# A change to a kernel

A Trainium2 kernel in raw Bass. Each change is traced through the code before it is run; then its result is given, and at the end why.

## The inputs

From the reference program:

~~~python
D_MODEL = 2048
BATCH = 1
SEQ = 256
DEPTH = 1
DEC_BATCH = 8
DEC_SEQ = 4
PAST_LEN = 2048
PAGE_SIZE = 128
CONV_WIDTH = D_MODEL // 2
CONV_K = 3
POOL_WIDTH = D_MODEL // 2
POOL_WINDOWS = (2, 4, 8, 16)
N_POOL_GROUPS = 4
POOL_GROUP = POOL_WIDTH // N_POOL_GROUPS
POOL_STATE = 15
CHUNK = 128
GMLP_WIDTH = D_MODEL // 2
GMLP_HEAD = 128
GMLP_HEADS = GMLP_WIDTH // GMLP_HEAD
N_BRANCH = 3
IN_COLS = 3 * CONV_WIDTH + POOL_WIDTH + 2 * GMLP_WIDTH + N_BRANCH * D_MODEL
N_GROUPS_MOE = 4
EXP_PER_GROUP = 4
N_EXPERTS = N_GROUPS_MOE * EXP_PER_GROUP
TOP_K = 2
D_FF_EXPERT = D_MODEL // 4
EPS = 1e-6
kernel_name = 'hybrid_conv_pool_gmlp_hmoe_step'
_drawn_inputs = setup_inputs
def setup_inputs(seed: int = 0) -> dict:
    key = jax.random.key(seed)
    ks = jax.random.split(key, 32)
    f32 = jnp.float32
    def nrm(k, shape, scale=1.0):
        return jax.random.normal(k, shape, f32) * scale
    D = D_MODEL
    return {
        'x_prompt': nrm(ks[0], (BATCH, SEQ, D)),
        'x_sample': nrm(ks[1], (DEC_BATCH, DEC_SEQ, D)),
        'c_prompt': nrm(ks[2], (BATCH, D)),
        'c_sample': nrm(ks[3], (DEC_BATCH, D)),
        'state_conv': nrm(ks[4], (DEPTH, DEC_BATCH, CONV_K - 1, CONV_WIDTH)),
        'state_pool': nrm(ks[5], (DEPTH, DEC_BATCH, POOL_STATE, POOL_WIDTH)),
        'w_ada': nrm(ks[6], (DEPTH, D, 6 * D), 0.2 * D ** -0.5),
        'b_ada': nrm(ks[7], (DEPTH, 6 * D), 0.01),
        'g_norm1': 1.0 + nrm(ks[8], (DEPTH, D), 0.05),
        'w_in': nrm(ks[9], (DEPTH, D, IN_COLS), D ** -0.5),
        'conv_w': nrm(ks[10], (DEPTH, CONV_K, CONV_WIDTH), CONV_K ** -0.5),
        'pool_w': nrm(ks[11], (DEPTH, N_POOL_GROUPS, POOL_GROUP, POOL_GROUP), POOL_GROUP ** -0.5),
        'pool_scale': 1.0 + nrm(ks[12], (DEPTH, POOL_WIDTH), 0.1),
        'g_v': 1.0 + nrm(ks[13], (DEPTH, GMLP_WIDTH), 0.05),
        'w_s': nrm(ks[14], (DEPTH, GMLP_HEADS, CHUNK, CHUNK), CHUNK ** -0.5),
        'b_s': 1.0 + nrm(ks[15], (DEPTH, GMLP_HEADS, CHUNK), 0.1),
        'w_br': nrm(ks[16], (DEPTH, N_BRANCH, CONV_WIDTH, D), CONV_WIDTH ** -0.5),
        'w_o': nrm(ks[17], (DEPTH, D, D), D ** -0.5),
        'g_norm2': 1.0 + nrm(ks[18], (DEPTH, D), 0.05),
        'w_rg': nrm(ks[19], (DEPTH, D, N_GROUPS_MOE), D ** -0.5),
        'b_rg': nrm(ks[20], (DEPTH, N_GROUPS_MOE), 0.01),
        'w_re': nrm(ks[21], (DEPTH, D, N_EXPERTS), D ** -0.5),
        'b_re': nrm(ks[22], (DEPTH, N_EXPERTS), 0.01),
        'w_gate': nrm(ks[23], (DEPTH, N_EXPERTS, D, D_FF_EXPERT), D ** -0.5),
        'w_up': nrm(ks[24], (DEPTH, N_EXPERTS, D, D_FF_EXPERT), D ** -0.5),
        'w_down': nrm(ks[25], (DEPTH, N_EXPERTS, D_FF_EXPERT, D), D_FF_EXPERT ** -0.5),
        'g_final': 1.0 + nrm(ks[26], (D,), 0.05),
    }
def setup_inputs(seed=0):
    import zlib
    import numpy as np
    out = dict(_drawn_inputs(seed))
    spreads = {}
    factors = {'b_ada': 2.971,
     'pool_scale': 4.403,
     'b_s': 4.389,
     'g_norm2': 4.323,
     'b_rg': 8.0,
     'b_re': 8.0}
    for name, (base, spread) in spreads.items():
        noise = np.random.default_rng([zlib.crc32(name.encode()), seed]).standard_normal(out[name].shape)
        drawn = base * np.exp(spread * noise) if base else spread * noise
        out[name] = __import__('jax').numpy.asarray(drawn.astype(out[name].dtype))
    for name, factor in factors.items():
        out[name] = (out[name] * factor).astype(out[name].dtype)
    return out
~~~

## The kernel

This version passes the check below. Parts that the changes do not touch are left out, as marked.

~~~python
from contextlib import ExitStack
import concourse.bass as bass
from concourse import mybir
from concourse.bass import ds
F32 = mybir.dt.float32
F32R = mybir.dt.float32r
I32 = mybir.dt.int32
ALU = mybir.AluOpType
ACT = mybir.ActivationFunctionType
AX_X = mybir.AxisListType.X
P = 128
D = 2048
KT = D // P
# ... lines 14 to 16 left out
T = TP + TS
# ... lines 18 to 20 left out
WT = W // P
NPAR = 4
PST = 15
HALF = 8
NSPL = 3
NE, EPG, NG = 16, 4, 4
NR = NG + NE
FF = D // 4
FT = FF // P
CAP = 64
# ... lines 31 to 36 stand in the diff
KB = 1024
SQ_BEFORE = 5
ADA1_BLOCKS = 8
ADA_CHUNKS = 4
# ... lines 41 to 56 left out
class Tally:
# ... lines 58 to 61 left out
    def loop_from(self, n, reg, per):
        self.at, self.reg, self.per, self.k = n, reg, per, 0
# ... lines 64 to 76 left out
def build(nc, x_in, c_in, conv_in, pool_in, par_in, inv_in, w_ada, w_mix, w_gt, w_br, w_o, pool_w, w_s, b_s,
          w_r, b_r, w_gate, w_up, w_down, y_out, conv_out, pool_out, v_out):
    ctx = ExitStack()
    with ctx:
# ... lines 81 to 96 left out
        BANK_OF = (5, 6, 7, 4, 0, 2, 3, 5, 6, 7, 4, 5)
# ... lines 98 to 107 left out
        dring = [at(f"dring{k}", 8 * KB * k, [P, D]) for k in range(12)]
# ... lines 109 to 129 left out
        x1, = region(o_y, o_p, ("x1", [P, KT, T], F32))
        h2, = region(o_y + 2 * KT * T * 4, o_p, ("h2", [P, KT, T], F32))
        thi, tlo = region(o_h, o_y, ("thi", [P, 2, D], F32R), ("tlo", [P, 2, D], F32R))
        sq4, = region(o_h, o_y, ("sq4", [P, KT, T], F32))
        o_x1 = o_y + KT * T * 4
        third, ylo, oh3, prompt_rows, sample_rows = region(
# ... lines 136 to 144 left out
        wr, mod, par, ident, ones, tri, iota, sel, sel2, w4, br, valid, lg, mk, cb, rk, sc, rnd, cbg, wS = region(
            o_p, o_end, *lasting)
        sg = at("sg", o_p, [P, FF])
        hidT = at("hidT", o_p, [P, FT, 2 * CAP])
# ... lines 149 to 152 left out
        sT = [sT0, sT1]
# ... lines 154 to 156 left out
        a1, a2, v_var, v_rs, v_t = region(
# ... lines 158 to 166 left out
        oh, yhi = region(o_q, o_end, ("oh", [P, 3, EPG * CAP], F32R), ("yhi", [P, D], F32R))
        early = [at("early0", o_x1 + size([P, D]), [P, 4, 512]), at("early1", o_q + size([P, 3, EPG * CAP]), [P, 4, 512])]
        bank_g = ctx.enter_context(nc.psum_tensor("bank_g", [P, 4, 512], F32))
        bank_y = ctx.enter_context(nc.psum_tensor("bank_y", [P, 4, 512], F32))
        bank = [bank_g[:, k, :] for k in range(4)] + [bank_y[:, k, :] for k in range(4)]
        R_VAR, R_STD, R_RS, R_TMP, R_MAX, R_EQ, R_FIRST, R_ONE = 0, 1, 2, 3, 4, 9, 29, 34
        R_LEFT, R_MAX2, R_FIRST2, R_ONE2, R_GRP, R_ARG, R_EXP, R_W1, R_W2, R_DEN = 54, 70, 74, 78, 94, 98, 106, 114, 118, 122
        def sem(name):
            return ctx.enter_context(nc.semaphore(name))
        x_loaded, c_loaded, par_loaded, mixpar_loaded, x1_loaded = (
            sem(n) for n in ("x_loaded", "c_loaded", "par_loaded", "mixpar_loaded", "x1_loaded"))
        slot_loaded = [sem(f"slot_loaded{k}") for k in range(12)]
# ... lines 179 to 192 left out
        sums_done, pool_mm, vtr_done, mix_mm = (sem(n) for n in ("sums_done", "pool_mm", "vtr_done", "mix_mm"))
        logit_sums, logits_done, htr_done, rank_done = (sem(n) for n in ("logit_sums", "logits_done", "htr_done", "rank_done"))
        gath_done, tr_done, st_done, scat_done, moe_used = (
            sem(n) for n in ("gath_done", "tr_done", "st_done", "scat_done", "moe_used"))
        sq_ready, std_ready, part_ready, hh_ready, hi_ready = (
            sem(n) for n in ("sq_ready", "std_ready", "part_ready", "hh_ready", "hi_ready"))
# ... lines 199 to 202 left out
        xg_a, gu_saved, sg_ready, st_ready, yhi_ready = (
            sem(n) for n in ("xg_a", "gu_saved", "sg_ready", "st_ready", "yhi_ready"))
        dch, var_ready, mod_ready, h_ready, hl_ready, lo_ready, rs_ready = (
            sem(n) for n in ("dch", "var_ready", "mod_ready", "h_ready", "hl_ready", "lo_ready", "rs_ready"))
        vn_ready, vtok_d, yc_ready, merged_ready, ml_ready, x1_ready, tlo_ready, sq15_ready = (
            sem(n) for n in ("vn_ready", "vtok_d", "yc_ready", "merged_ready", "ml_ready", "x1_ready", "tlo_ready", "sq15_ready"))
        exp_in, mk_ready, rounds_ready, oh_ready, gc_ready, xg_d, hid_ready, ylo_ready, acc_ready, round_ready, y_ready = (
            sem(n) for n in ("exp_in", "mk_ready", "rounds_ready", "oh_ready", "gc_ready", "xg_d", "hid_ready",
                             "ylo_ready", "acc_ready", "round_ready", "y_ready"))
        hidt_ready, ws_ready, pads_ready = sem("hidt_ready"), sem("ws_ready"), sem("pads_ready")
        sums4_ready, diag_ready, gf_ready, last_rs = (sem(n) for n in ("sums4_ready", "diag_ready", "gf_ready", "last_rs"))
# ... lines 214 to 217 left out
        pch, consts, masked, ya_ready, d_ready, ybs_ready, ycs_ready, sqs_ready, hs_ready, yp_ready = (
            sem(n) for n in ("pch", "consts", "masked", "ya_ready", "d_ready", "ybs_ready", "ycs_ready", "sqs_ready",
                             "hs_ready", "yp_ready"))
        def first_unit(u):
            h, t = u // FIRST, u % FIRST
            src = first_raw[:, u] if u < NSPL else mixw[t // 2][:, HALF * (t % 2):HALF * (t % 2 + 1), :]
# ... lines 224 to 252 left out
        def _(sp):
# ... lines 254 to 260 left out
            for k in range(8):
                sp.dma_start(ring8[k][:], ada_src(slice(4 * (k // 4), 4 * (k // 4) + 1), k % 4))\
                    .then_inc(slot_loaded[k], 16)
            def first_load(u):
                src, loaded, _, _, _ = first_unit(u)
# ... lines 266 to 270 left out
                sp.dma_start(src, w_mix[t, :, HALF * h:HALF * (h + 1), :]).then_inc(loaded, 16)
            for u in range(NSPL):
                first_load(u)
            for k in range(8):
                sp.wait_ge(ada_used, k + 1)
                blk = 1 + 4 * (k // 4)
                sp.dma_start(ring8[k][:], ada_src(slice(blk, blk + 1), k % 4)).then_inc(slot_loaded[k], 16)
            def ada_late(n, j):
# ... lines 279 to 281 left out
                elif j < 2:
                    sp.wait_ge(sums_done, 1)
# ... lines 284 to 322 left out
            def ada_load(i, a):
                sp.wait_ge(ada_used, i * SET_CHUNKS + (ADA1_USED + a - 1))
                j, h = a // 2, a % 2
                for b in range(2):
                    src = w_ada[ds(i * 2 + (ADA1_BLOCKS + b), 1), j:j + 1, :, 2 * h:2 * h + 2, :]
# ... lines 328 to 363 left out
            def pair_load(n, c, by=3):
                k = (c + by) % 12
                e = ds(n * 2 + c % 2, 1)
                if c < GU_CHUNKS:
                    sp.dma_start(ring8[k][:], gate_up(n, c)).then_inc(slot_loaded[k], 16)
# ... lines 369 to 374 stand in the diff
                pair_load(0, c)
            sp.wait_ge(merged_ready, KT + 1)
            sp.dma_start(x1[:], x_in).then_inc(x1_loaded, 16)
            sp.wait_ge(ml_ready, 4)
            for c in (3, 4):
                pair_load(0, c)
            for s in range(3):
                wo_load(1, s)
            pair_load(0, 5)
            sp.dma_start(early[0][:], gate_up(0, 12)).then_inc(early_loaded[0], 16)
            with sp.Fori(2, 5) as v:
# ... lines 386 to 388 left out
            for f in range(13, KT):
                sp.wait_ge(lo_ready, WO_BASE + 2 * f + 2)
                pair_load(0, 9 + f % 3)
            sp.wait_ge(w_used, ALL_HALVES + NSPL)
            for c in (6, 7, 8):
                pair_load(0, c)
            sp.wait_ge(mk_ready, 1)
            sp.dma_start(early[1][:], gate_up(0, 13)).then_inc(early_loaded[1], 16)
            for c in range(14, PAIR_CHUNKS):
                sp.wait_ge(moe_used, c + 1 - 14)
                pair_load(0, c, 1)
# ... lines 400 to 422 stand in the diff
            sp.wait_ge(v_stored, 16)
            for k in range(2):
                sp.wait_ge(pst_stored[k], 16 * WT // 2)
        @block.gpsimd
        def _(gp):
# ... lines 428 to 457 left out
            for f in range(WT):
# ... lines 459 to 476 left out
                gp.tensor_tensor(yl, bg, yh.bitcast(F32), ALU.subtract).then_inc(ya_ready, 1)
# ... lines 478 to 490 left out
                src, src_s, bufs = pp[:], ps_[:], [pa, pb_]
                for k in range(n):
# ... lines 493 to 498 left out
                    src, src_s = dst, dst_s
# ... lines 500 to 505 left out
                gp.tensor_tensor(p_s, mean_s[:, :, 16:20], ps_[:, :, 16:20], ALU.subtract).then_inc(d_ready, 1)
# ... lines 507 to 512 left out
            for f in range(WT):
# ... lines 514 to 517 left out
                gp.tensor_tensor(ysp[:, 4 * f + 2, :], proj[:, 4 * f + 2, :],
                                 ysp[:, 4 * f + 3, :].bitcast(F32), ALU.subtract).then_inc(ybs_ready, 1)
            gp.wait_ge(v_stored, 16)
            gp.wait_ge(vtr_done, 6)
            for f in range(WT):
# ... lines 523 to 525 left out
                gp.tensor_tensor(ysp[:, 5 * WT + f, :], proj[:, 5 * WT + f, :],
                                 ysp[:, 4 * WT + f, :].bitcast(F32), ALU.subtract).then_inc(ycs_ready, 1)
# ... lines 528 to 542 left out
            for f in range(KT):
                gp.wait_ge(x1_ready, 3 + f + 1)
                gp.tensor_tensor(h2[:, f, TP:T].rearrange("p (b l) -> p b l", l=NL), x1[:, f, TP:T].rearrange("p (b l) -> p b l", l=NL),
                                 a2[:, f, 1:NSEQ].unsqueeze(2).broadcast_to([P, NB, NL]), ALU.mult).then_inc(xa_sample, 1)
                if f < KT - 1:
                    chain.link(gp.tensor_tensor(sqt[:] if f else sqs[:], x1[:, f, :], x1[:, f, :], ALU.mult))
                    if f:
                        last = gp.tensor_tensor(sqs[:], sqs[:], sqt[:], ALU.add)
                        chain.link(last) if f < KT - 2 else last.then_inc(sqs_ready, 1)
            for q in range(BATCHES):
                gp.wait_ge(sq_ready, SQ_BEFORE + q + 1)
# ... lines 554 to 563 stand in the diff
            act.sem_inc(sig_ready, 3)
            for s in from_one["scalar"]:
                act.sem_inc(s, 1)
            def split_hi(unit):
                src, loaded, value, u, b = unit
                act.wait_ge(loaded, value)
                act.wait_ge(w_used, u + 1)
                act.activation(wh[:, b], src, ACT.Copy).then_inc(hi_ready, 1)
            def root(n):
                act.wait_ge(var_ready, n)
                act.activation(v_rs[:], v_var[:], ACT.Sqrt).then_inc(std_ready, 1)
            def save_part(n, used=None):
                act.wait_ge(ada_used, n * 4 + 4 if used is None else used)
                act.wait_ge(ada_sel, n + 1)
                act.activation(part[:], bank[6][:], ACT.Copy).then_inc(part_ready, 1)
# ... lines 579 to 585 left out
            for q in range(4):
                act.activation(sq1[:, 4 * q:4 * q + 4, :], xa[:, 4 * q:4 * q + 4, :], ACT.Square).then_inc(sq_ready, 1)
            root(1)
            def h_heads(q):
                modulate(xa, a1, SH1, q, q + 1)
                act.wait_ge(hp_ready, q + 1)
                act.activation(hh[:, 4 * q:4 * q + 4, :], xa[:, 4 * q:4 * q + 4, :], ACT.Copy).then_inc(hh_ready, 1)
            def first_of(u):
                return first_unit(u) if u < 2 * FIRST else mix_unit(FIRST_IT, u - 2 * FIRST)
            def save_first(t):
                act.wait_ge(w_used, t + 1 + NSPL)
                act.activation(partial[:, t, :], bank[t % MIX_RING][:, 0:T], ACT.Copy).then_inc(first_saved, 1)
# ... lines 598 to 624 left out
            def mix_step(it, s, unit):
                split_hi(unit(it, 2 * s + 3))
                act.wait_ge(w_used, it * 12 + (2 * s + 2 + NSPL))
                act.activation(proj[:, ds(it * MIX_RING + s, 1), :].rearrange("p a t -> p (a t)"),
                               bank[s][:, 0:T], ACT.Copy).then_inc(tile_saved, 1)
# ... lines 630 to 639 left out
            for s in range(MIX_RING):
                mix_step(MIX_IT - 1, s, mix_then_gates)
                if s == 0:
                    for f in range(WT):
                        act.wait_ge(pool_mm, f + 1)
                        act.activation(proj[:, 4 * f + 2, :], bank[6 + f % 2][:, 0:T], ACT.Copy,
                                       scale=par[:, C_PS + f:C_PS + f + 1]).then_inc(yb_ready, 1)
# ... lines 647 to 650 left out
                    act.activation(vsq[:], proj[:, 4 * WT:5 * WT, :], ACT.Square).then_inc(sq_ready, 1)
# ... lines 652 to 655 left out
            def merged_heads(q):
                act.wait_ge(merged_ready, 4 * q + 4 + 1)
                act.activation(mh[:, 4 * q:4 * q + 4, :], merged[:, 4 * q:4 * q + 4, :], ACT.Copy).then_inc(mh_ready, 1)
# ... lines 659 to 680 left out
            act.activation(v_rs[:, TP:T].rearrange("p (b l) -> p b l", l=NL),
                           bank[3][:, 1:NSEQ].unsqueeze(2).broadcast_to([P, NB, NL]), ACT.Copy).then_inc(shx_ready, 1)
            for f in range(KT):
# ... lines 684 to 687 left out
                act.activation(h2[:, f, 0:TP], x1[:, f, 0:TP], ACT.Copy, scale=a2[:, f, 0:1]).then_inc(xa_prompt, 1)
# ... lines 689 to 695 left out
            act.activation(lgp[:], bank[4][:, 0:T], ACT.Copy).then_inc(lgp_ready, 1)
            act.wait_ge(var_ready, 3)
            act.activation(rt[:, :, R_STD:R_STD + 1], rt[:, :, R_VAR:R_VAR + 1], ACT.Sqrt).then_inc(std_ready, 1)
            def take(u):
# ... lines 700 to 703 left out
                if t_ == 2:
                    last = act.activation(third[0:2 * TS, 512 * q:512 * q + 512], b[0:2 * TS, :], ACT.Copy, scale=r[0:2 * TS, :])
                else:
                    last = act.activation(thi[:, t_, 512 * q:512 * q + 512], b, ACT.Copy, scale=r)
                last.then_inc(thi_ready, 1)
# ... lines 709 to 715 stand in the diff
                    act.wait_ge(gath_done, i * 8 + (2 * q + 1) + 1)
                    act.activation(xg[:, 4 * q:4 * q + 2, :], bank[7 if first and q == 0 else 2].rearrange("p (a n) -> p a n", a=2), ACT.Copy)\
                        .then_inc(xg_a, 1)
                    if first and q == 0:
                        act.wait_ge(exp_in, 1)
                        act.activation(rt[:, :, R_EXP:R_EXP + 8], rt[:, :, R_ARG:R_ARG + 8], ACT.Exp).then_inc(exp_ready, 1)
                    if first and q == 1:
                        for u in (9, 10, 11):
                            take(u)
                for p in range(2):
                    m1 = i * 2 + (p + 1)
                    act.wait_ge(moe_used, m1 * PAIR_CHUNKS - (PAIR_CHUNKS - GU_CHUNKS))
                    act.activation(sg[:], bank[0][:], ACT.Silu).then_inc(sg_ready, 1)
                    act.wait_ge(st_done, m1 + 1)
# ... lines 730 to 754 stand in the diff
            dve.sem_inc(x1_ready, 3)
            dve.sem_inc(ylo_ready, 4)
            dve.sem_inc(acc_ready, BATCHES)
            for s in from_one["vector"]:
                dve.sem_inc(s, 1)
            def tt(out, a, b, op):
                return dve.tensor_tensor(out, a, b, op)
            def split_lo(unit):
                src, _, _, u, b = unit
                dve.wait_ge(hi_ready, u + 1)
                tt(wl[:, b], src, wh[:, b].bitcast(F32), ALU.subtract).then_inc(lo_ready, 1)
# ... lines 766 to 799 left out
            dve.wait_ge(sums_done, 1)
# ... lines 801 to 803 left out
            def h_quarter(q):
# ... lines 805 to 810 left out
                tt(hl[:, sl, :], xa[:, sl, :], hh[:, sl, :].bitcast(F32), ALU.subtract).then_inc(hl_ready, 1)
# ... lines 812 to 839 left out
            for s in range(MIX_RING):
                for k in (2 * s + 3, 2 * s + 4):
                    split_lo(mix_then_gates(MIX_IT - 1, k))
                if s == 1:
                    dve.wait_ge(sums_done, 2)
# ... lines 845 to 863 left out
            def merged_rests(q):
                dve.wait_ge(mh_ready, q + 1)
                sl = slice(4 * q, 4 * q + 4)
                tt(ml[:, sl, :], merged[:, sl, :], mh[:, sl, :].bitcast(F32), ALU.subtract).then_inc(ml_ready, 1)
# ... lines 868 to 909 left out
            for f in range(KT):
# ... lines 911 to 914 left out
                if f < 4:
                    dve.wait_ge(sh_hi, f + 1)
                    to = third[96:96 + NSEQ, 512 * f:512 * f + 512]
                    tt(to, bank[4 + f][96:96 + NSEQ, :], to.bitcast(F32), ALU.subtract).then_inc(sh_lo, 1)
                if f == 4:
                    dve.wait_ge(shl_done, 1)
                    tt(shl[:], bank[3][:, T:T + 96].rearrange("p (t e) -> p t e", e=32)[:, :, 0:NR],
                       br[:].unsqueeze(1).broadcast_to([P, 3, NR]), ALU.add).then_inc(shl_ready, 1)
            dve.wait_ge(x1_ready, 3 + KT)
            tt(lgp[:], x1[:, KT - 1, :], x1[:, KT - 1, :], ALU.mult).then_inc(sq15_ready, 1)
# ... lines 925 to 945 left out
            def rest(u):
# ... lines 947 to 951 left out
                dve.scalar_tensor_tensor(to, bank[BANK_OF[u]][rows, :], rt[rows, t_, R_RS:R_RS + 1], head.bitcast(F32),
                                         ALU.mult, ALU.subtract).then_inc(tlo_ready, 1)
# ... lines 954 to 967 left out
            tt(by4(mk[:]), by4(col(R_EQ, NE)), each4(col(R_GRP, NG), NG), ALU.mult).then_inc(mk_ready, 1)
            chain.link(tt(col(R_ARG, NG), lg[:, :, 0:NG], wide(col(R_MAX), NG), ALU.subtract))
            tt(col(R_ARG + NG, NG), col(R_MAX2, NG), col(R_MAX + 1, NG), ALU.subtract).then_inc(exp_in, 1)
# ... lines 971 to 979 left out
            def weigh(four):
                dve.tensor_copy(cbg[:], cb[:, :, four]).then_inc(cbg_ready, 1)
            def one_hot(four):
                tt(oh[:].rearrange("p t (e c) -> p t e c", e=EPG),
                   iota[:].unsqueeze(1).unsqueeze(1).broadcast_to([P, 3, EPG, CAP]),
                   rk[:, :, four].unsqueeze(3).broadcast_to([P, 3, EPG, CAP]), ALU.is_equal).then_inc(oh_ready, 1)
            one_hot(slice(0, EPG))
            dve.tensor_scalar(rk[:, :, NE:NE + EPG], rk[:, :, 0:EPG], -float(CAP), None, ALU.add)
            rest(2)
            rest(3)
            rest(4)
            def count_rounds():
                dve.tensor_scalar(sc[:, 0, 1:6], iota[:, 0:5], float(CAP), None, ALU.mult)
# ... lines 993 to 1000 stand in the diff
                chain.link(dve.tensor_scalar(col(R_W1, NG), col(R_EXP + NG, NG), 1.0, None, ALU.add))
                chain.link(tt(col(R_W1, NG), col(R_W1, NG), wide(col(R_DEN), NG), ALU.mult))
                chain.link(dve.reciprocal(col(R_W1, NG), col(R_W1, NG)))
                chain.link(tt(col(R_W2, NG), col(R_W1, NG), col(R_EXP + NG, NG), ALU.mult))
                chain.link(tt(best, best, each4(col(R_W1, NG), NG), ALU.mult))
                chain.link(tt(second, second, each4(col(R_W2, NG), NG), ALU.mult))
                chain.link(tt(best, best, second, ALU.add))
# ... lines 1008 to 1017 stand in the diff
                tt(four_seqs(scaled[:]), four_seqs(b[:, :, TP:T]),
                   mod[:, GT2 + 4 * q:GT2 + 4 * q + 4, 1:NSEQ].unsqueeze(3).broadcast_to([P, 4, NB, NL]), ALU.mult)\
                    .then_inc(dch, 1)
                for k in range(4):
                    f = 4 * q + k
                    dve.scalar_tensor_tensor(x1[:, f, 0:TP], b[:, k, 0:TP], mod[:, GT2 + f, 0:1], x1[:, f, 0:TP],
# ... lines 1024 to 1030 stand in the diff
                save_gather(0)
                if first:
                    for u in (5, 6):
                        rest(u)
                    count_rounds()
                    combine()
                    rest(7)
                    rest(8)
                for p in range(2):
                    m1 = i * 2 + (p + 1)
                    total = i * (2 * BATCHES) + p * BATCHES
                    idle = first and p == 0
                    for q in range(3):
                        if p == 0:
                            save_gather(q + 1)
                        if idle and q == 0:
# ... lines 1047 to 1053 stand in the diff
                    for h in range(2):
                        c = T + 2 * p + h
# ... lines 1056 to 1093 stand in the diff
            dve.tensor_scalar(lc(0), bank_g[:, 1, 0:3], 1.0 / (32 * D), EPS, ALU.mult, ALU.add).then_inc(var_ready, 1)
            dve.wait_ge(std_ready, 4)
            chain.link(dve.reciprocal(lc(6), lc(3)))
            chain.link(dve.scalar_tensor_tensor(lc(9), lc(6), -0.5, lc(6), ALU.mult, ALU.mult))
            chain.link(tt(lc(9), lc(9), lc(0), ALU.mult))
# ... lines 1099 to 1109 stand in the diff
            pe.sem_inc(scat_done, BATCHES)
            for s in from_one["tensor"]:
                pe.sem_inc(s, 1)
            mm = pe.matmul
            def sums(src, n, b, q_of):
                for f in range(n):
                    if f % q_of == 0:
                        sums.quarter += 1
                        pe.wait_ge(sq_ready, sums.quarter)
                    last = mm(bank[b][:, 0:T], ones[:], src[:, f, :], start=f == 0, stop=f == n - 1)
                last.then_inc(sums_done, 1)
# ... lines 1121 to 1234 left out
            for h in range(WT):
# ... lines 1236 to 1242 left out
                mm(b[:, TP:T], vtok[0:TS, 2, P * h:P * h + P], bd[:, h, :], start=True, stop=True).then_inc(mix_mm, 1)
# ... lines 1244 to 1246 left out
            def branch(ot, n):
                pe.wait_ge([ya_ready, ybs_ready, ycs_ready][n], [WT, 2 * WT, 2 * WT][n])
                first = ysp[:, 0:4 * WT, :].rearrange("p (f k) t -> p k f t", k=4)
# ... lines 1250 to 1277 left out
            def shifts():
                pe.wait_ge(merged_ready, KT + 1)
                for f in range(KT):
                    c = f % 4
                    last = mm(bank[3][32 * c:32 * c + 32, 0:NSEQ], wr[:, f, :], mod[:, SH2 + f, :], start=f < 4, stop=f >= KT - 4,
                              tile_position=(0, 32 * c))
# ... lines 1284 to 1296 left out
                                  start=True, stop=True, **({} if n == P else {"tile_position": (0, n * d)}))
                return last
            def logits(q):
                for c in range(4):
# ... lines 1301 to 1303 left out
                    mm(bank[4][32 * c:32 * c + 32, 0:T], wr[:, f, :], h2[:, f, :], start=q == 0, stop=q == 3 and c > 0,
                       tile_position=(0, 32 * c))
            for f in range(KT):
# ... lines 1307 to 1314 left out
                if f == 0:
                    pe.wait_ge(shx_ready, 1)
                    by_token(v_rs, T, NR, bank[3]).then_inc(shl_done, 1)
# ... lines 1318 to 1323 left out
            def turn(units):
                for u in units:
# ... lines 1326 to 1328 left out
                    before = [v for v in range(u) if BANK_OF[v] == BANK_OF[u]]
# ... lines 1330 to 1338 left out
                                      start=True, stop=True, **({} if n == P else {"tile_position": (0, TS * d)}))
# ... lines 1340 to 1343 left out
            mm(bank[4][0:32, 0:T], sumrow[:], sqs[:], start=False, stop=False, tile_position=(0, 0))
            pe.wait_ge(sq15_ready, 1)
            mm(bank[4][0:32, 0:T], sumrow[:], lgp[:], start=False, stop=True, tile_position=(0, 0)).then_inc(logit_sums, 1)
# ... lines 1347 to 1352 left out
            marks = mk[:].rearrange("p t e -> p (t e)")
            mm(bank[1][:, 0:3 * NE], tri[:], marks, start=True, stop=False)
            mm(bank[1][:, NE:3 * NE].rearrange("p (t e) -> p t e", e=NE), ones[:],
               mk[:, 0:1, :].broadcast_to([P, 2, NE]), start=False, stop=False)
# ... lines 1357 to 1368 stand in the diff
                    piece_read((2, 6, 7, 10)[q])
                if q:
                    pe.wait_ge(xg_a, i * 4 + q)
                    pe.wait_ge(xg_d, i * 4 + q)
                else:
                    pe.wait_ge(st_ready, i * 2 + 1)
                    pe.wait_ge(ws_ready, i * 2 + 1)
                def to(d):
                    return bank[((7, 4) if first and q == 0 else (2, 3))[d // 2]][:, 256 * (d % 2):256 * (d % 2) + 256], P * (4 * q + d)
                for d in range(4):
                    out, f0 = to(d)
                    if first and q == 0 and d == 2:
# ... lines 1381 to 1388 left out
                for d in range(4):
                    out, f0 = to(d)
# ... lines 1391 to 1393 left out
            def chunk_wait(m, c, by=3):
                k = (c + by) % 12
                pe.wait_ge(slot_loaded[k], m * 32 + (16 * (c // 12 + 1) + slot_uses(k)))
                return k
            def early_chunks():
                for h in range(2):
                    pe.wait_ge(early_loaded[h], 16)
                    pe.sem_inc(slot_loaded[1 + h], 16)
                return early
            def third_rows(i):
                pe.wait_ge(oh_ready, i + 1)
                pe.wait_ge(hid_ready, i * 2 + 1)
                for t_ in range(3):
# ... lines 1407 to 1413 stand in the diff
                    piece_read(4)
                for p in range(2):
                    m = i * 2 + p
                    total = i * (2 * BATCHES) + p * BATCHES
                    idle = first and p == 0
                    slots = [slice(CAP * (2 * p + h), CAP * (2 * p + h) + CAP) for h in range(2)]
                    pe.wait_ge(hid_ready, m + 1)
                    for c in range(4):
                        for b in range(2):
                            if idle and 4 * c + 2 * b == 12:
                                held = early_chunks()
                            else:
                                held = [ring8[chunk_wait(m, 4 * c + 2 * b + h, 1 if idle and c == 3 else 3)] for h in range(2)]
                            for k in range(4):
# ... lines 1428 to 1430 left out
                                done = [mm(bank[b][CAP * h:CAP * h + CAP, :], xg[:, kt, slots[h]], held[h][:, k, :],
                                           start=kt == 0, stop=kt == KT - 1, tile_position=(0, CAP * h)) for h in range(2)]
                            for last in done:
                                last.then_inc(moe_used, 1)
                        if idle and c == 1:
                            turn((9, 10, 11))
                        if p == 0 and c < 3:
                            gather(i, c + 1, first)
# ... lines 1439 to 1445 stand in the diff
                    pair = slice(2 * CAP * p, 2 * CAP * (p + 1))
                    for t_, (c0, n) in enumerate(TT):
                        mm(bank[3][:, c0:c0 + n], oh[:, t_, pair].bitcast(F32), ident[:, 0:n], start=True, stop=True)
                    for t_ in range(3):
# ... lines 1450 to 1462 stand in the diff
                            done = [mm(bank_y[CAP * h:CAP * h + CAP, b, :], hidT[:, c, CAP * h:CAP * h + CAP],
                                       held[h][:, 512 * b:512 * b + 512], start=c == 0, stop=c == FT - 1,
                                       tile_position=(0, CAP * h)) for h in range(2)]
                        for last in done:
# ... lines 1467 to 1480 stand in the diff
                    pe.wait_ge(sq_ready, SQ_BEFORE + f // 4 + 1)
                last = mm(bank_g[32 * c:32 * c + 32, 0, 0:T], ones[:, 0:32], sq4[:, f, :], start=f < 4, stop=f >= KT - 4,
                          tile_position=(0, 32 * c))
            last.then_inc(sums_done, 1)
            pe.wait_ge(sums4_ready, 1)
            for t_, (c0, n) in enumerate(TT):
                last = mm(bank_g[0:n, 1, t_:t_ + 1], sums4[:, c0:c0 + n], ones[:, 0:1], start=True, stop=True)
            last.then_inc(sums_done, 1)
            pe.wait_ge(diag_ready, 1)
            for t_, (c0, n) in enumerate(TT):
                last = mm(bank_g[:, 2, c0:c0 + n], ones[0:n, :], diag[0:n, t_, 0:n], start=True, stop=True)
            last.then_inc(sums_done, 1)
# ... lines 1493 to 1499 left out
     pool_scale, g_v, w_s, b_s, w_br, w_o, g_norm2, w_rg, b_rg, w_re, b_re, w_gate, w_up, w_down, g_final) = (
# ... lines 1501 to 1542 left out
~~~

## The check

Each version is built for the chip and then run in the instruction-level simulator with its race detector on. The run must end, and the outputs must be finite and agree with the reference within bounds. A version can fail by a data race, a semaphore race, a deadlock, NaN or inf, wrong values, a read of memory that it has not written, or a refusal by the build. The simulator fills memory that was never written with NaN and refuses most reads of bytes that still belong to an earlier tile. The race detector takes semaphore waits and drains, with what follows from them, as order. Queue order serves between TensorE's matmuls and transposes, except in the row-tile case below; on another engine it does not order a compute instruction's write after an earlier compute instruction's read, whatever the distance. It also counts as data races, when nothing orders them, two engines on one PSUM bank and 32-partition quadrant, reads included; two matmuls from different row tiles of one tiling mode into one bank and quadrant; and two Pool instructions in which different Q7 cores both read or both write the same 16 partitions, the cores being counted from each operand's start partition. A wait on an engine's compute instruction covers its earlier compute instructions. Most reads of SBUF or PSUM bytes last written under another tensor's name are refused, padding included.

## Change 1, to the kernel above

~~~diff
--- before.py
+++ after.py
@@ -31,6 +31,7 @@
 NPAIR = NE // 2
 PAIR_CHUNKS = 24
 GU_CHUNKS = 16
+ROUND_CHUNKS = NPAIR * PAIR_CHUNKS
 BATCHES = 4
 EPS = 1e-6
 BIG = 3.0e38
@@ -369,6 +370,16 @@
                 else:
                     src = w_down[e].rearrange("a (k p) n -> p (a k) n", p=P)
                     sp.dma_start(dring[k][:], src[:, (c - GU_CHUNKS) // 2, :]).then_inc(slot_loaded[k], 16)
+            def end_load(c):
+                k = (c + 3) % 12
+                j = (c - GU_CHUNKS) // 2
+                src = w_down[2 * (NPAIR - 1) + c % 2].rearrange("(k p) n -> p k n", p=P)
+                if j < 2:
+                    sp.dma_start(dring[k][:].rearrange("p (k n) -> p k n", k=2), src[:, 2 * j:2 * j + 2, 0:1024])\
+                        .then_inc(slot_loaded[k], 16)
+                else:
+                    sp.dma_start(dring[k][:].rearrange("p (k n) -> p k n", k=4), src[:, :, 512 * j:512 * j + 512])\
+                        .then_inc(slot_loaded[k], 16)
             sp.wait_ge(lo_ready, WO_BASE)
             sp.wait_ge(ada_used, 32 + 4 * KT)
             for c in range(3):
@@ -400,23 +411,29 @@
             for c in range(PAIR_CHUNKS):
                 sp.wait_ge(moe_used, PAIR_CHUNKS + c + 1 - (10 if c < 10 else 14 if c < 12 else 12))
                 pair_load(1, c)
-            with sp.Fori(2, NPAIR) as n:
+            with sp.Fori(2, NPAIR - 1) as n:
                 for c in range(PAIR_CHUNKS):
                     sp.wait_ge(moe_used, n * PAIR_CHUNKS + (c + 1 - 12))
                     pair_load(n, c)
             sp.wait_ge(rounds_ready, 1)
-            rounds = sp.value_load(rnd[0:1, 0:1], min_val=1, max_val=-(-T // CAP))
-            with sp.If(rounds > 1):
-                with sp.Fori(1, rounds) as r:
-                    with sp.Fori(0, NPAIR) as n:
+            again = sp.value_load(rnd[0:1, 2:3], min_val=0, max_val=-(-T // CAP) - 1)
+            with sp.If(again > 0):
+                with sp.Fori(0, again) as r:
+                    for c in range(PAIR_CHUNKS):
+                        sp.wait_ge(moe_used, r * ROUND_CHUNKS + ((NPAIR - 1) * PAIR_CHUNKS + c + 1 - 12))
+                        pair_load(NPAIR - 1, c)
+                    with sp.Fori(0, NPAIR - 1) as n:
                         for c in range(PAIR_CHUNKS):
-                            sp.wait_ge(moe_used, r * (PAIR_CHUNKS * NPAIR) + n * PAIR_CHUNKS + (c + 1 - 12))
+                            sp.wait_ge(moe_used, r * ROUND_CHUNKS + n * PAIR_CHUNKS + (ROUND_CHUNKS + c + 1 - 12))
                             pair_load(n, c)
+            for c in range(PAIR_CHUNKS):
+                sp.wait_ge(moe_used, again * ROUND_CHUNKS + ((NPAIR - 1) * PAIR_CHUNKS + c + 1 - 12))
+                if c < GU_CHUNKS:
+                    pair_load(NPAIR - 1, c)
+                else:
+                    end_load(c)
             for q in range(4):
-                if q < 3:
-                    sp.wait_ge(y_ready, q + 1)
-                else:
-                    sp.wait_ge(yp_ready, 1)
+                sp.wait_ge(y_ready, q + 1)
                 sp.dma_start(y_out[:, 4 * q:4 * q + 4, :], h2[:, 4 * q:4 * q + 4, :]).then_inc(stores, 16)
             sp.wait_ge(stores, 16 * 4)
             sp.wait_ge(conv_stored, 16)
@@ -554,10 +571,6 @@
                 for f in range(4 * q, 4 * q + 4):
                     last = gp.tensor_scalar(h2[:, f, :], x1[:, f, :], par[:, C_GF + f:C_GF + f + 1], 0.0, ALU.mult, ALU.add)
                 last.then_inc(gf_ready, 1)
-            gp.wait_ge(gf_ready, BATCHES)
-            gp.wait_ge(last_rs, 1)
-            gp.tensor_tensor(h2[:, 12:KT, :], h2[:, 12:KT, :], v_rs[:].unsqueeze(1).broadcast_to([P, 4, T]), ALU.mult)\
-                .then_inc(yp_ready, 1)
         @block.scalar
         def _(act):
             act.sem_inc(tile_saved, MIX_RING)
@@ -709,7 +722,12 @@
             act.wait_ge(rs_ready, 1)
             for u in range(9):
                 take(u)
-            def experts(i, first):
+            def save_block(b):
+                act.activation(yhi[:, 512 * b:512 * b + 512], bank_y[:, b, :], ACT.Copy, scale=wS[:, 0:1]).then_inc(yhi_ready, 1)
+            def squares(q, total):
+                act.wait_ge(acc_ready, total + (6 + q))
+                act.activation(sq4[:, 4 * q:4 * q + 4, :], x1[:, 4 * q:4 * q + 4, :], ACT.Square).then_inc(sq_ready, 1)
+            def experts(i, first, final=False):
                 act.wait_ge(oh3_done, i + 1)
                 act.activation(oh3[:], bank[1][:, 0:EPG * CAP], ACT.Copy).then_inc(oh3_ready, 1)
                 for q in range(4):
@@ -730,25 +748,34 @@
                     act.activation(sT[p][:], bank[3][:, 0:T], ACT.Copy).then_inc(st_ready, 1)
                     act.wait_ge(tr_done, m1 + 1)
                     act.activation(hidT[:], bank[2].rearrange("p (f c) -> p f c", f=FT), ACT.Copy).then_inc(hidt_ready, 1)
-                    act.wait_ge(moe_used, m1 * PAIR_CHUNKS)
                     act.wait_ge(ws_ready, m1 + 1)
-                    for b in range(4):
-                        act.activation(yhi[:, 512 * b:512 * b + 512], bank_y[:, b, :], ACT.Copy, scale=wS[:, 0:1])\
-                            .then_inc(yhi_ready, 1)
+                    if p == 1 and final:
+                        total = i * (2 * BATCHES) + BATCHES
+                        act.wait_ge(moe_used, m1 * PAIR_CHUNKS - 4)
+                        save_block(0)
+                        save_block(1)
+                        act.wait_ge(moe_used, m1 * PAIR_CHUNKS - 2)
+                        save_block(2)
+                        squares(0, total)
+                        squares(1, total)
+                        act.wait_ge(moe_used, m1 * PAIR_CHUNKS)
+                        save_block(3)
+                        squares(2, total)
+                        squares(3, total)
+                    else:
+                        act.wait_ge(moe_used, m1 * PAIR_CHUNKS)
+                        for b in range(4):
+                            save_block(b)
             experts(0, True)
             act.wait_ge(rounds_ready, 1)
-            groups = act.value_load(rnd[0:1, 1:2], min_val=NG, max_val=NG * -(-T // CAP))
-            with act.Fori(1, groups) as i:
+            last_group = act.value_load(rnd[0:1, 3:4], min_val=NG - 1, max_val=NG * -(-T // CAP) - 1)
+            with act.Fori(1, last_group) as i:
                 experts(i, False)
-            for q in range(BATCHES):
-                act.wait_ge(acc_ready, groups * (2 * BATCHES) + (q + 2))
-                act.activation(sq4[:, 4 * q:4 * q + 4, :], x1[:, 4 * q:4 * q + 4, :], ACT.Square).then_inc(sq_ready, 1)
+            experts(last_group, False, True)
             act.wait_ge(sums_done, 3)
             act.activation(sums4[:], bank_g[:, 0, 0:T], ACT.Copy).then_inc(sums4_ready, 1)
             act.wait_ge(var_ready, 4)
             act.activation(sc[:, 0, 3:6], sc[:, 0, 0:3], ACT.Sqrt).then_inc(std_ready, 1)
-            act.wait_ge(sums_done, 5)
-            act.activation(v_rs[:], bank_g[:, 2, 0:T], ACT.Copy).then_inc(last_rs, 1)
         @block.vector
         def _(dve):
             chain = Tally(dve, dch)
@@ -993,8 +1020,8 @@
                 chain.link(dve.tensor_reduce(sc[:, 0, 0:1], sc[:, 0, 8:8 + NE], AX_X, ALU.max))
                 chain.link(tt(sc[:, 0, 1:6], sc[:, 0, 0:1].broadcast_to([P, 5]), sc[:, 0, 1:6], ALU.is_gt))
                 chain.link(dve.tensor_reduce(sc[:, 0, 6:7], sc[:, 0, 1:6], AX_X, ALU.add))
-                dve.tensor_copy(rnd[:, 0:1], sc[:, 0, 6:7])
-                dve.tensor_scalar(rnd[:, 1:2], sc[:, 0, 6:7], float(NG), None, ALU.mult).then_inc(rounds_ready, 1)
+                dve.tensor_scalar(rnd[:, 2:3], sc[:, 0, 6:7], -1.0, None, ALU.add)
+                dve.tensor_scalar(rnd[:, 3:4], sc[:, 0, 6:7], float(NG), -1.0, ALU.mult, ALU.add).then_inc(rounds_ready, 1)
             def combine():
                 dve.wait_ge(exp_ready, 1)
                 reduce(col(R_DEN), col(R_EXP, NG), ALU.add)
@@ -1008,10 +1035,8 @@
                 chain.link(tt(by4(cb[:, :, 0:NE]), best, each4(col(R_GRP, NG), NG), ALU.mult))
                 chain.link(dve.tensor_copy(cb[:, :, NE:NE + EPG], cb[:, :, 0:EPG]))
                 weigh(slice(0, EPG))
-            def save_scat(q, total, b=bank_y):
+            def save_scat(q, total, b):
                 dve.wait_ge(scat_done, total + (q + 1))
-                if b is not bank_y:
-                    dve.wait_ge(acc_ready, total + (q + 1))
                 four = slice(4 * q, 4 * q + 4)
                 def four_seqs(ap):
                     return ap.rearrange("p f (b l) -> p f b l", l=NL)
@@ -1024,7 +1049,12 @@
                                              ALU.mult, ALU.add)
                 chain.after()
                 tt(x1[:, four, TP:T], x1[:, four, TP:T], scaled[:], ALU.add).then_inc(acc_ready, 1)
-            def experts(i, g, first):
+            def rest_out(b, total):
+                dve.wait_ge(yhi_ready, total + (b + 1))
+                dve.scalar_tensor_tensor(ylo[:, 512 * b:512 * b + 512], bank_y[:, b, :], wS[:, 0:1],
+                                         yhi[:, 512 * b:512 * b + 512].bitcast(F32), ALU.mult, ALU.subtract)\
+                    .then_inc(ylo_ready, 1)
+            def experts(i, g, first, final=False, turned=None):
                 def save_gather(q):
                     dve.wait_ge(gath_done, i * 8 + (2 * q + 2) + 1)
                     dve.tensor_copy(xg[:, 4 * q + 2:4 * q + 4, :], bank[4 if first and q == 0 else 3].rearrange("p (a n) -> p a n", a=2)).then_inc(xg_d, 1)
@@ -1047,7 +1077,7 @@
                             for u in (9, 10, 11):
                                 rest(u)
                         if not idle:
-                            save_scat(q, total)
+                            save_scat(q, total, bank_y)
                     dve.wait_ge(sg_ready, m1)
                     tt(sg[:], sg[:], bank[1][:], ALU.mult).then_inc(hid_ready, 1)
                     dve.wait_ge(st_ready, m1 + 1)
@@ -1056,38 +1086,48 @@
                         last = dve.tensor_copy(wS[CAP * h:CAP * h + CAP, :], bank[3][CAP * h:CAP * h + CAP, c:c + 1])
                     last.then_inc(ws_ready, 1)
                     if not idle:
-                        save_scat(3, total)
-                    if p == 1:
+                        save_scat(3, total, bank_y)
+                    if p == 1 and not final:
                         dve.wait_ge(st_done, m1 + 1)
                         weigh(ds(g * EPG + EPG, EPG))
+                        if turned is not None:
+                            dve.wait_ge(round_ready, turned)
                         one_hot(ds(g * EPG + EPG, EPG))
-                    for b in range(4):
-                        dve.wait_ge(yhi_ready, i * 8 + (4 * p + b + 1))
-                        dve.scalar_tensor_tensor(ylo[:, 512 * b:512 * b + 512], bank_y[:, b, :], wS[:, 0:1],
-                                                 yhi[:, 512 * b:512 * b + 512].bitcast(F32), ALU.mult, ALU.subtract)\
-                            .then_inc(ylo_ready, 1)
+                    if p == 1 and final:
+                        rest_out(0, total)
+                        rest_out(1, total)
+                        save_scat(0, total + BATCHES, bank_g)
+                        save_scat(1, total + BATCHES, bank_g)
+                        rest_out(2, total)
+                        save_scat(2, total + BATCHES, bank_g)
+                        rest_out(3, total)
+                        save_scat(3, total + BATCHES, bank_g)
+                    else:
+                        for b in range(4):
+                            rest_out(b, total)
             def next_round(r):
                 dve.wait_ge(oh_ready, r * NG + (NG + 1))
                 dve.tensor_scalar(rk[:], rk[:], -float(CAP), None, ALU.add).then_inc(round_ready, 1)
-                dve.wait_ge(round_ready, r + 1)
             experts(0, 0, True)
-            links = chain.n
-            with dve.Fori(1, NG) as g:
-                chain.loop_from(links - 2 * BATCHES, g, 2 * BATCHES)
+            dve.wait_ge(rounds_ready, 1)
+            again = dve.value_load(rnd[0:1, 2:3], min_val=0, max_val=-(-T // CAP) - 1)
+            last_group = dve.value_load(rnd[0:1, 3:4], min_val=NG - 1, max_val=NG * -(-T // CAP) - 1)
+            links = chain.n - 2 * BATCHES
+            with dve.Fori(1, NG - 1) as g:
+                chain.loop_from(links, g, 2 * BATCHES)
                 experts(g, g, False)
-            next_round(0)
-            dve.wait_ge(rounds_ready, 1)
-            rounds = dve.value_load(rnd[0:1, 0:1], min_val=1, max_val=-(-T // CAP))
-            with dve.If(rounds > 1):
-                with dve.Fori(1, rounds) as r:
-                    with dve.Fori(0, NG) as g:
-                        i = r * NG + g
-                        chain.loop_from(links - 2 * BATCHES, i, 2 * BATCHES)
-                        experts(i, g, False)
+            with dve.If(again > 0):
+                with dve.Fori(0, again) as r:
+                    i = r * NG + (NG - 1)
+                    chain.loop_from(links, i, 2 * BATCHES)
+                    experts(i, NG - 1, False)
                     next_round(r)
-            chain.loop_from(links - 2 * BATCHES, rounds, BATCHES * NPAIR)
-            for q in range(BATCHES):
-                save_scat(q, rounds * (BATCHES * NPAIR), bank_y[:] if q % 2 else bank_g[:])
+                    with dve.Fori(0, NG - 1) as g:
+                        i = r * NG + g + NG
+                        chain.loop_from(links, i, 2 * BATCHES)
+                        experts(i, g, False, turned=r + 1)
+            chain.loop_from(links, last_group, 2 * BATCHES)
+            experts(last_group, NG - 1, False, True)
             def lc(a):
                 return sc[:, 0, a:a + 3]
             dve.wait_ge(sums_done, 4)
@@ -1099,11 +1139,11 @@
             chain.link(dve.scalar_tensor_tensor(lc(6), lc(9), 1.5, lc(6), ALU.add, ALU.mult))
             tt(diag[:], ident[:].unsqueeze(1).broadcast_to([P, 3, P]), lc(6).unsqueeze(2).broadcast_to([P, 3, P]), ALU.mult)\
                 .then_inc(diag_ready, 1)
-            dve.wait_ge(last_rs, 1)
-            for q in range(3):
+            dve.wait_ge(sums_done, 5)
+            for q in range(BATCHES):
                 dve.wait_ge(gf_ready, q + 1)
                 four = slice(4 * q, 4 * q + 4)
-                tt(h2[:, four, :], h2[:, four, :], v_rs[:].unsqueeze(1).broadcast_to([P, 4, T]), ALU.mult).then_inc(y_ready, 1)
+                tt(h2[:, four, :], h2[:, four, :], bank_g[:, 2:3, 0:T].broadcast_to([P, 4, T]), ALU.mult).then_inc(y_ready, 1)
         @block.tensor
         def _(pe):
             pe.sem_inc(w_used, NSPL)
@@ -1357,12 +1397,12 @@
             mm(bank[1][:, 2 * NE:3 * NE], ones[:], mk[:, 1, :], start=False, stop=True)
             mm(bank[1][:, 64:64 + 3 * NE], ones[:], marks, start=True, stop=True).then_inc(rank_done, 1)
             turn((7, 8))
-            def scatter(q, before, freed, b=bank_y):
+            def scatter(q, p, freed, b):
                 pe.wait_ge(acc_ready, freed)
                 for k in range(4):
                     f0 = P * (4 * q + k)
-                    mm(b[:, k, 0:T], yhi[:, f0:f0 + P], sT[before][:], start=True, stop=False)
-                    last = mm(b[:, k, 0:T], ylo[:, f0:f0 + P], sT[before][:], start=False, stop=True)
+                    mm(b[:, k, 0:T], yhi[:, f0:f0 + P], sT[p][:], start=True, stop=False)
+                    last = mm(b[:, k, 0:T], ylo[:, f0:f0 + P], sT[p][:], start=False, stop=True)
                 last.then_inc(scat_done, 1)
             def gather(i, q, first):
                 if first:
@@ -1407,7 +1447,37 @@
                     last = mm(bank[1][:, 0:EPG * CAP], (prompt_rows if t_ < 2 else sample_rows)[:], oh[:, t_, :], start=t_ == 0,
                               stop=t_ == 2)
                 last.then_inc(oh3_done, 1)
-            def experts(i, first):
+            def end_blocks(m, total):
+                for c in range(FT):
+                    if c % 2 == 0:
+                        held = [dring[chunk_wait(m, GU_CHUNKS + c + h)] for h in range(2)]
+                    for b in range(2):
+                        n0 = 1024 * (c % 2) + 512 * b
+                        done = [mm(bank_y[CAP * h:CAP * h + CAP, b, :], hidT[:, c, CAP * h:CAP * h + CAP], held[h][:, n0:n0 + 512],
+                                   start=c == 0, stop=c == FT - 1, tile_position=(0, CAP * h)) for h in range(2)]
+                    if c % 2 == 1:
+                        for last in done:
+                            last.then_inc(moe_used, 1)
+                for b in range(2, 4):
+                    if b == 2:
+                        pe.wait_ge(st_ready, m + 2)
+                        pe.wait_ge(ylo_ready, total + 5)
+                        scatter(0, 1, total + 5, bank_g)
+                        pe.wait_ge(ylo_ready, total + 6)
+                        scatter(1, 1, total + 6, bank_g)
+                    else:
+                        pe.wait_ge(ylo_ready, total + 7)
+                        scatter(2, 1, total + 7, bank_g)
+                    held = [dring[chunk_wait(m, GU_CHUNKS + 2 * b + h)] for h in range(2)]
+                    for c in range(FT):
+                        done = [mm(bank_y[CAP * h:CAP * h + CAP, b, :], hidT[:, c, CAP * h:CAP * h + CAP],
+                                   held[h][:, 512 * c:512 * c + 512], start=c == 0, stop=c == FT - 1,
+                                   tile_position=(0, CAP * h)) for h in range(2)]
+                    for last in done:
+                        last.then_inc(moe_used, 1)
+                pe.wait_ge(ylo_ready, total + 8)
+                scatter(3, 1, total + 8, bank_g)
+            def experts(i, first, final=False):
                 third_rows(i)
                 gather(i, 0, first)
                 if first:
@@ -1439,7 +1509,7 @@
                         if c == 0:
                             pe.wait_ge(ylo_ready, m * 4 + 4)
                         if c < 3 and not idle:
-                            scatter(c, 1 - p, total + (c + 1))
+                            scatter(c, 1 - p, total + (c + 1), bank_y)
                     pe.wait_ge(st_ready, m + 1)
                     pe.wait_ge(ws_ready, m + 1)
                     pe.wait_ge(cbg_ready, i + 1)
@@ -1450,13 +1520,16 @@
                         last = mm(bank[3][:, T:T + EPG], oh[:, t_, pair].bitcast(F32), cbg[:, t_, :], start=t_ == 0, stop=t_ == 2)
                     last.then_inc(st_done, 1)
                     if not idle:
-                        scatter(3, 1 - p, total + 4)
+                        scatter(3, 1 - p, total + 4, bank_y)
                     pe.wait_ge(hid_ready, m + 2)
                     for f in range(FT):
                         last = mm(bank[2][:, P * f:P * f + P], sg[:, P * f:P * f + P], ident[:], start=True, stop=True)
                     last.then_inc(tr_done, 1)
                     pe.wait_ge(acc_ready, total + (BATCHES + 1))
                     pe.wait_ge(hidt_ready, m + 1)
+                    if p == 1 and final:
+                        end_blocks(m, total)
+                        continue
                     for c in range(FT):
                         held = [dring[chunk_wait(m, GU_CHUNKS + 2 * c + h, 1 if idle else 3)] for h in range(2)]
                         for b in range(4):
@@ -1467,14 +1540,11 @@
                             last.then_inc(moe_used, 1)
             experts(0, True)
             pe.wait_ge(rounds_ready, 1)
-            groups = pe.value_load(rnd[0:1, 1:2], min_val=NG, max_val=NG * -(-T // CAP))
-            with pe.Fori(1, groups) as i:
+            last_group = pe.value_load(rnd[0:1, 3:4], min_val=NG - 1, max_val=NG * -(-T // CAP) - 1)
+            with pe.Fori(1, last_group) as i:
                 experts(i, False)
-            total = groups * (2 * BATCHES)
-            for q in range(BATCHES):
-                pe.wait_ge(ylo_ready, groups * 8 + (4 if q else 1))
-                scatter(q, 1, total + max(1, q), bank_y if q % 2 else bank_g)
-            pe.wait_ge(acc_ready, total + BATCHES)
+            experts(last_group, False, True)
+            pe.wait_ge(acc_ready, last_group * (2 * BATCHES) + (3 * BATCHES + 1))
             for f in range(KT):
                 c = f % 4
                 if c == 0:
~~~

### Trace

1. The diff in order.
 - `ROUND_CHUNKS` = 8·24 = 192.
 - SP: new `end_load`; pair 7 leaves the loops over `n`, and the last one is loaded last; `rnd` column 2 replaces 0; the y stores wait on `y_ready` only.
 - Pool: the last quarter's multiply is gone.
 - ACT: `save_block`, `squares`, and a `final` path with partial `moe_used` waits; the `last_rs` copy is gone.
 - DVE: `rnd[:, 2:4]`; `save_scat` loses its `acc_ready` wait; `rest_out` is added; the round loops are rotated; the `round_ready` wait moves; the final multiply reads `bank_g[:, 2:3]`.
 - PE: `end_blocks`; `scatter` takes its bank from the caller; the last group is peeled; there is a new last `acc_ready` wait.

2. Loop ranges. With R rounds, `rnd[2]` = R−1 and `rnd[3]` = 4R−1. R=1 gives again=0 and last_group L=3; R=5 gives 4 and 19, the declared maxima. PE and ACT run group 0, then 1..L−1, then L. DVE runs 0, then 1 and 2, then per r: 4r+3, 4r+4, 4r+5, 4r+6. For R=2 that is 0,1,2,3,4,5,6, then 7 = L. `rounds_ready` is incremented by the second `rnd` write, which covers the first, and DVE now waits on it before its own loads. The width of `rnd` is declared in left-out lines, so the printed code neither shows nor contradicts that column 3 exists.

3. SP. Pairs 0 and 1 go first, then 2..6. In round r, pair 7 waits r·192+168+c−11, and pair n of the next round waits (r·192+n·24)+192+c−11. The final pair 7 waits again·192+168+c−11. Each is the global chunk count less 12, so each slot's previous chunk is released. PE's `m*32` for the slots still holds, because `end_load` gives 16 per chunk on the same `k`.

4. Do the new chunks match the PE indices? c=16,17: rows k=0,1, columns 0:1024. c=18,19: k=2,3. c=20,21: all k, columns 1024:1536. c=22,23: 1536:2048. PE at c=0 takes chunks 16,17 with n0=0,512; at c=1, n0=1024,1536; at c=2 it takes 18,19. b=2 takes 20,21 at `512 * c`, and b=3 takes 22,23. All match, and expert 14+c%2 is the one for h. The DMA and the matmuls both use the name `dring`.

5. `moe_used` in the final pair: 16 for gate/up, then 2 at c=1, 2 at c=3, 2 at b=2, 2 at b=3, total 24. ACT waits m1·24−4 (blocks 0 and 1 complete), −2 (block 2) and 0 (block 3). The −4 increment sits on b=1 of c=3, after b=0; the Trainium skill's TensorE page says matmuls complete in program order, so bank_y 0 is complete too.

6. Semaphore bases. `ylo_ready` starts at 4, so block b of pair m gives 4m+5+b. With total=4m, PE waits total+5, 6, 7, 8 before scatters 0..3, each reading 512 columns of its own block. `scat_done` starts at 4 and holds total+4 when pair 6's data has been scattered; `save_scat(q, total + BATCHES)` waits total+5+q. `acc_ready` must stand at 5 before any save, since the first scatter waits 5; it holds total+5 when the ordinary saves end. Scatter q waits total+5+q and save q leaves total+6+q. `squares(q)` waits exactly that. The last PE wait is 8L+13 = total+9, all four saves.

7. Is there a cycle? PE does blocks 0 and 1. ACT saves 0 and 1; DVE does rests 0 and 1. PE scatters 0; DVE saves 0; PE scatters 1 (needs total+6); DVE saves 1. PE does block 2; ACT saves block 2, then squares 0 and 1, whose saves need nothing further from ACT. DVE rest 2 lets PE scatter 2; PE does block 3; ACT saves it; DVE save 2 and rest 3 follow; PE scatters 3; DVE saves 3; ACT squares 2 and 3. Every wait looks back, so no cycle.

8. `bank_g` under scatter 0. Banks 0 and 1 were read for sg: `hid_ready` m+2. Bank 2 was read into `hidT`: `hidt_ready`. Bank 3 was read by ACT into sT: `st_ready` m+2. Bank 3 was also read by DVE into `wS`, which precedes rest 0 in DVE order, so `ylo_ready` total+5 covers it. Bank_y b=2,3 is written only after ACT and DVE have read banks 0,1 of it: PE waits `ylo_ready` total+6 first. ACT and DVE meet on no bank, as rest b waits `yhi_ready` total+b+1. Bank_y's older contents are released by `acc_ready` total+5.

9. The removed `acc_ready` wait in `save_scat` guarded `scaled`: the next save writes what the earlier save's add reads, which DVE queue order does not cover. Now save q waits for scatter q, and scatter q waited total+5+q, which the preceding save's last add gives. The order comes back through PE. Rests between the saves touch neither `scaled` nor x1.

10. Squares are earlier. `sq4` shares bytes with thi and tlo, whose last readers are the gathers; those all precede p=1 on PE, before −4. Pool then writes h2 quarter 0 while block 3 may still run. Does live data sit there? h2 follows the span from `o_x1` and is bounded by `o_p`; hidT and sg begin at `o_p`, oh at `o_q` with yhi after it, and the ring is elsewhere. The old code already let Pool write h2 during later scatters and saves that read ylo, yhi, sT and scaled. hidT, wS and dring are the only additional readers, and the first two lie from `o_p` up. No overlap shows.

11. Rounds and one-hots. Group 4r+3 calls `one_hot(ds(16, 4))`, with `oh_ready` then 1+4r+4, which `next_round` awaits. `rk` is decremented and `round_ready` becomes r+1. Group 4r+4 waits `turned` = r+1 before it reads `rk`; `weigh` reads only cb. Group 4r+7 in the next trip follows those waits. L makes no one-hot; it needs L+1, which L−1 supplied.

12. Chain. experts(0) leaves chain.n; links = n−8 and per = 8, so group i starts at n+8(i−1), L included. L adds 12 links in sequence, and the norm's links follow on.

13. Final multiply. `sums_done` 5 completes bank_g 2 with `ones`×diag, all partitions, 288 columns. One PSUM and one SBUF input are legal on VectorE by the Trainium skill's PSUM page. `gf_ready` q+1 precedes each quarter, `y_ready` reaches 4, and SP waits 1..4. No printed line still waits on `yp_ready` or `last_rs`.

14. Weighing: the riskiest accesses are the saves reusing `scaled` and scatter 0 over bank 3; they close by `pe.wait_ge(acc_ready, freed)` and `pe.wait_ge(ylo_ready, total + 5)`. What stays open is only the unseen width of `rnd` and the layout around h2. The forecast is a pass.

Verdict before the run: it passes the check (chance of passing: 84 in 100).

### Result

The version passed the check. It also gave the right result on a Trainium2 chip.

## Why change 1 passed

A near version failed with a data race:

~~~text
PsumBankConflict: PSUM bank conflict (core 0): DVE READ(bank_g) and the earlier PE WRITE(bank_g) both use PSUM bank 0, partitions 0-31, and nothing orders them: the earlier instruction is PE instruction #8647 and engine DVE is only synchronized with PE instructions through #8646.
Prior Instruction I-10003 :  PE Matmult wait:S[sq_ready]>=6 out=[dt.float32@bank_g_set:[[2048, 32], [1, 288]]] in=[dt.float32@sq4_117_set:[[4608, 128], [1, 288]], dt.float32@ones_128_set:[[128, 128], [1, 32]]] start_tensor_calc=True stop_tensor_calc=False tile_size=(128, 32) tile_position=(0, 0) 
[cut]
~~~

From that version to this one (the hunks that bear on the fault; 6 others are left out):

~~~diff
--- before.py
+++ after.py
@@ -1544,5 +1545,5 @@
                 experts(i, False)
             experts(last_group, False, True)
-            pe.wait_ge(acc_ready, last_group * (2 * BATCHES) + (3 * BATCHES))
+            pe.wait_ge(acc_ready, last_group * (2 * BATCHES) + (3 * BATCHES + 1))
             for f in range(KT):
                 c = f % 4
~~~

The easiest place to break is the hand-over of `bank_g` to the norm. `squares(0, total)` needs only the first of the final saves, as the old squares did, so `sq_ready` can reach 6 while later scatters and saves are pending. What is new is that the fourth save reads `bank_g`, where the old one read `bank_y`. Only PE's last `acc_ready` wait keeps the f = 0 matmul off bank 0 until DVE has finished `save_scat(3, total + BATCHES, bank_g)`, which reads columns in all four banks of the tensor.

For the last pair, total = 8L + 4. The count stands at total + 1 before its ordinary saves, total + 5 after them and total + 9 = 8L + 13 after the four final ones. `(3 * BATCHES + 1)` asks for exactly that. The near version asked for 8L + 12, which three final saves satisfy. That is the old wait's value, `groups * 8 + 4` with groups = L + 1, and it was enough while the third save was the last to read `bank_g`. Its message names a PE matmul with `wait:S[sq_ready]>=6`, output in bank 0, partitions 0-31, against a DVE read of `bank_g`. The reader is likely the fourth save, since PE instruction #8647 lies just past #8646, the last one DVE was synchronized with.

The deciding rule comes from the message and the stated check: two engines on one PSUM bank and quadrant need an order between them. The Trainium skill's PSUM page says that such a collision raises an error and can corrupt reads. The near version on a chip: not run.

The trace in hindsight. Step 6 decided it: "The last PE wait is 8L+13 = total+9, all four saves", and the near version's count is exactly one lower. Step 14 ranked `scaled` and bank 3 as riskiest, though the neighbouring failure lay at the wait counted in step 6. Step 2 left the width of `rnd` open, step 10 rested on layout lines left out, and step 12 on the left-out body of `Tally`; the simulator pass settles these for the checked run, and the chip run gave the right result for its input. Which of the extra rounds executed is not shown.

To carry over. When the last save changes which PSUM tensor it reads, recount the wait before that tensor's reuse from the semaphore's real starting value: one too few leaves the last reader unordered with the next matmul.
